# A change to a kernel

A Trainium2 kernel in Tile for eight cores. Each change is traced through the code before it is run; then its result is given, and at the end why.

## The inputs

From the reference program:

~~~python
D_MODEL = 1024
BATCH = 1
SEQ = 256
DEPTH = 2
HEAD_DIM = 64
A_GROUPS = 4
A_CHUNK = 128
A_GROUP_DIM = 128
A_WIDTH = A_GROUPS * A_GROUP_DIM
B_PATTERNS = ((128, 1), (512, 4), (2048, 16))
B_GROUPS = len(B_PATTERNS)
B_HEADS_PER_GROUP = 4
B_WIDTH = B_GROUPS * B_HEADS_PER_GROUP * HEAD_DIM
B_OUT = B_HEADS_PER_GROUP * HEAD_DIM
B_QBLOCK = 128
C_HEADS = 8
C_WIDTH = C_HEADS * HEAD_DIM
C_QBLOCK = 128
N_BRANCH = 3
SPLIT_A = 2 * A_WIDTH
SPLIT_B = SPLIT_A + 3 * B_WIDTH
SPLIT_C = SPLIT_B + 3 * C_WIDTH
IN_COLS = SPLIT_C + N_BRANCH * D_MODEL
D_FF = 2816
EPS = 1e-6
kernel_name = "hybrid_gated_gmlp_dilated_stickbreaking_block"
_first_inputs = setup_float32
_narrow_inputs = setup_float32
~~~

The reference program's inputs, by name, type and shape, before any split over the cores:

~~~text
x: bfloat16 [1, 256, 1024]
ffn1_pre_g: bfloat16 [2, 1024]
ffn1_wi: bfloat16 [2, 1024, 5632]
ffn1_wo: bfloat16 [2, 2816, 1024]
ffn1_post_g: bfloat16 [2, 1024]
mix_pre_g: bfloat16 [2, 1024]
w_in: bfloat16 [2, 1024, 7936]
a_ln_g: bfloat16 [2, 512]
a_ln_b: bfloat16 [2, 512]
a_ws: bfloat16 [2, 4, 128, 128]
a_bs: bfloat16 [2, 4, 128]
w_pa: bfloat16 [2, 512, 1024]
w_pb: bfloat16 [2, 256, 1024]
w_pc: bfloat16 [2, 512, 1024]
w_o: bfloat16 [2, 1024, 1024]
mix_post_g: bfloat16 [2, 1024]
ffn2_pre_g: bfloat16 [2, 1024]
ffn2_wi: bfloat16 [2, 1024, 5632]
ffn2_wo: bfloat16 [2, 2816, 1024]
ffn2_post_g: bfloat16 [2, 1024]
~~~

## The kernel

This version passes the check below. Lines that stand in the diff are not repeated here, as marked.

~~~python
from concourse import mybir, bass
BF = mybir.dt.bfloat16
F32 = mybir.dt.float32
I32 = mybir.dt.int32
ALU = mybir.AluOpType
ACT = mybir.ActivationFunctionType
AX = mybir.AxisListType
EPS = 1e-6
NEG = -1e30
SA, SB, SC = 1024, 3328, 4864
M8 = ("core_a", "core_b", "hbm")
def input_shard_spec():
    spec = {"x": (None, None, M8)}
    for g in ("ffn1_pre_g", "ffn1_post_g", "mix_pre_g", "mix_post_g", "ffn2_pre_g", "ffn2_post_g",
              "a_ln_g", "a_ln_b"):
        spec[g] = (None, M8)
    for w in ("ffn1_wo", "ffn2_wo", "w_pa", "w_pb", "w_pc", "w_o"):
        spec[w] = (None, None, M8)
    spec["a_ws"] = (None, ("core_a", "core_b"), None, None)
    spec["a_bs"] = (None, ("core_a", "core_b"), None)
    return spec
def kernel(tc, ins, outs):
    nc = tc.nc
    out = outs[0]
    pid = nc.partition_id()
    with tc.sbuf_pool(name="sb", bufs=1) as pool, tc.sbuf_pool(name="wk", bufs=2) as wk, \
            tc.psum_pool(name="ps", bufs=1) as pp:
        Body(tc, nc, ins, out, pid, pool, wk, pp).run()
class Body:
    def __init__(s, tc, nc, ins, out, pid, pool, wk, pp):
# ... lines 31 to 37 stand in the diff
        s.n += 1
        return s.wk.tile(shape, dt, name=f"{tag}_{s.n}", tag=tag, bufs=2 if tag in ("gs", "th", "pp", "aa", "xt", "xg", "xn", "V2", "Rc", "q", "gg") else 1)
    def bank(s, dt=F32):
        s.n += 1
        return s.pp.tile([128, 512 if dt == F32 else 1024], dt, name=f"bk_{s.n}", tag="bk", bufs=6)
    def load_ffn(s, l, f):
        nc, pid = s.nc, s.pid
        wi, wo = s.ins[f"ffn{f}_wi"], s.ins[f"ffn{f}_wo"]
        g = s.pool.tile([128, 8, 352], BF, name=f"wg{f}{l}", tag="wg", bufs=3)
        u = s.pool.tile([128, 8, 352], BF, name=f"wu{f}{l}", tag="wu", bufs=3)
        o = s.pool.tile([128, 8, 3, 128], BF, name=f"wo{f}{l}", tag="wo", bufs=3)
        def wic(dst, h, off):
            ks = slice(4 * h, 4 * h + 4)
            s.chunks.append(lambda: nc.sync.dma_start(out=dst[:, ks], in_=wi[l, 512 * h:512 * h + 512, bass.ds(pid * 352 + off, 352)].rearrange("(k p) c -> p k c", p=128)))
        for h in range(2):
            wic(g, h, 0)
            wic(u, h, 2816)
        wv = wo[l].rearrange("(r f) c -> f r c", r=8)
        def woc():
            for h in range(2):
                nc.sync.dma_start(out=o[:, 4 * h:4 * h + 4, 0:2], in_=wo[l].rearrange("(r f) c -> r f c", r=8)[4 * h:4 * h + 4, 0:256].rearrange("r (p j) c -> p r (j c)", j=2))
        s.chunks.append(woc)
        s.chunks.append(lambda: nc.sync.dma_start(out=o[0:96, :, 2], in_=wv[256:352]))
        return g, u, o
    def load_mix(s, l):
        nc, pid, ins = s.nc, s.pid, s.ins
        w = s.pool.tile([128, 8, 1280], BF, name=f"win{l}", tag="win", bufs=1)
        src = ins["w_in"]
        def col(dst, base, n):
            s.chunks.append(lambda: nc.sync.dma_start(out=w[:, :, dst:dst + n], in_=src[l, :, bass.ds(base, n)].rearrange("(k p) c -> p k c", p=128)))
        hd = (pid // 2) * 64
        col(576, pid * 64 + 512, 64)
        col(640, pid * 64 + (SB + 1024), 64)
        for g in range(3):
            col(704 + 64 * g, hd + (SA + 1536 + 256 * g), 64)
        col(256, hd + (SA + 512), 64)
        col(320, pid * 64 + SB, 64)
        col(384, hd + (SA + 768 + 512), 64)
        col(448, pid * 64 + (SB + 512), 64)
        col(0, hd + SA, 64)
        col(64, hd + (SA + 256), 64)
        col(128, hd + (SA + 768), 64)
        col(192, hd + (SA + 768 + 256), 64)
        col(512, pid * 64, 64)
        for g in range(3):
            col(896 + 128 * g, pid * 128 + (SC + 1024 * g), 128)
        wac = s.T([128, 8, 128], BF, f"wac{l}")
        s.chunks.append(lambda: nc.sync.dma_start(out=wac[64:128], in_=ins["w_pc"][l].rearrange("(r p) c -> p r c", p=64)))
        s.chunks.append(lambda: nc.sync.dma_start(out=wac[0:64], in_=ins["w_pa"][l].rearrange("(r p) c -> p r c", p=64)))
        wb = s.T([64, 4, 128], BF, f"wb{l}")
        s.chunks.append(lambda: nc.sync.dma_start(out=wb[:], in_=ins["w_pb"][l].rearrange("(r p) c -> p r c", p=64)))
# ... lines 89 to 188 stand in the diff
            for f in (1, 2):
                names += [(f"a{f}{l}{j}", [128, 8, 256], BF, f"act{j}") for j in range(3)]
                names += [(f"s{f}{l}", [128, 8, 2], F32, None)]
                names += [(f"x{f}{l}", [128, 8, 256], BF, "x"), (f"r{f}{l}", [128, 8, 2], F32, None)]
            names += [(f"ln{l}", [128, 8, 4], F32, None), (f"a{l}", [64, 8, 256], BF, "ya"), (f"c{l}", [128, 8, 256], BF, "yc"),
                      (f"b{l}", [64, 8, 128], BF, "yb"), (f"m{l}", [128, 8, 256], BF, "mg"), (f"sm{l}", [128, 8, 2], F32, None),
                      (f"xm{l}", [128, 8, 256], BF, "x"), (f"rm{l}", [128, 8, 2], F32, None)]
        names = [n for n in names if n[0] not in ("x21", "r21")]
        names += [("s0", [128, 8, 2], F32, None), ("x0", [128, 8, 256], BF, "x")]
        names += [(f"o{t}", [128, 8, 128], BF, None) for t in range(2)]
        xo = {"x0": 0, "x10": 1, "xm0": 0, "x20": 1, "x11": 0, "xm1": 1}
        s.ex, bufs = {}, {}
        for i, (n, sh, dt, tag) in enumerate(names):
            tag = n if tag is None else (f"xg{xo[n]}" if tag == "x" else tag)
            if tag not in bufs:
                bufs[tag] = s.T(sh, dt, "r_" + tag)
            s.ex[n] = (i, bufs[tag])
        return len(names), [b[:] for b in bufs.values()]
    def send(s, name, src, lo=0, hi=None):
        i, buf = s.ex[name]
        o = buf[lo:hi] if hi is not None else buf[:]
        inc = s.cc.remote_dma_broadcast_einops(o, src, remote_sem=s.cc.sems[i], repeat="R p f -> S p R f")
        s.cc.wait_inc(s.cc.sems[i], inc, acquire=[buf[:]])
# ... lines 212 to 219 stand in the diff
        return o
    def finish_R(s, r):
        nc = s.nc
        ss = s.rsum(r, "ssr")
        s.V2 = s.W([128, 2], F32, "V2")
# ... lines 225 to 230 stand in the diff
        s.Rb = s.W([128, 256], F32, "Rb")
        nc.scalar.copy(s.Rb[:], b[:, 0:256])
    def xg_send(s, name, xg):
        nc = s.nc
        xt = s.W([128, 256], BF, "xt")
# ... lines 236 to 264 stand in the diff
                nc.gpsimd.tensor_tensor(out=xp[:, t], in0=s.x[:, t], in1=s.pre[:, i + 1], op=ALU.mult)
        c4 = s.W([128, 2], F32, "c4")
        if epsV2:
            nc.vector.tensor_scalar(out=c4[:], in0=s.V2[:], scalar1=4 * EPS, scalar2=None, op0=ALU.mult)
        else:
            nc.vector.memset(c4[:], 4 * EPS)
        for t in range(2):
            if not last:
                nc.vector.tensor_tensor(out=ygn[:, t], in0=y[t], in1=s.pn[:, i], op=ALU.mult)
# ... lines 274 to 279 stand in the diff
        nc.gpsimd.tensor_tensor(out=q[:], in0=v1[:], in1=s.mh[:], op=ALU.pow)
        xn = s.W([128, 2, 128], BF if last else F32, "xfin" if last else "xn")
        def do_xn():
            for t in range(2):
                nc.vector.scalar_tensor_tensor(out=xn[:, t], in0=yg[:, t], scalar=q[:, t:t + 1], in1=s.x[:, t], op0=ALU.mult, op1=ALU.add)
        if last:
            for t in range(2):
                nc.vector.scalar_tensor_tensor(out=xn[:, t], in0=yg[:, t], scalar=q[:, t:t + 1], in1=s.x[:, t], op0=ALU.mult, op1=ALU.add)
                O = s.send(f"o{t}", xn[:, t])
                nc.sync.dma_start(out=s.out[0, 128 * t:128 * t + 128, :].rearrange("p (r d) -> p r d", r=8), in_=O[:])
            return None
        st2 = s.T([128, 2], F32, f"st2_{sname}")
        xg = s.W([128, 2, 128], BF, "xg")
        def do_xg():
# ... lines 294 to 316 stand in the diff
            cs = slice(j, 256, 2) if j < 2 else slice(256, 352)
# ... lines 318 to 323 stand in the diff
            nc.vector.tensor_tensor(out=gs[0:m], in0=bg[0:m, 0:256], in1=s.Rb[0:m], op=ALU.mult)
            th = s.W([128, 256], F32, "th")
            nc.scalar.activation(th[0:m], gs[0:m], ACT.Tanh, scale=0.5)
            p = s.W([128, 256], F32, "pp")
            nc.vector.scalar_tensor_tensor(out=p[0:m], in0=th[0:m], scalar=1.0, in1=gs[0:m], op0=ALU.add, op1=ALU.mult)
            a = s.W([128, 256], BF, "aa")
# ... lines 330 to 335 stand in the diff
        for j in range(3):
            m = 128 if j < 2 else 96
            for t in range(2):
# ... lines 339 to 349 stand in the diff
                nc.tensor.matmul(b[0:m, 0:256], lhsT=w[:, k, c0:c0 + m], rhs=X[:, k, :], start=(k == 0), stop=(k == 7))
# ... lines 351 to 362 stand in the diff
        x2 = s.W([128, 2, 64], F32, "vx2")
        nc.scalar.activation(x2[:], av[:], ACT.Square)
        wv = s.W([128, 2, 64], F32, "vw")
        nc.vector.tensor_scalar(out=wv[:], in0=x2[:], scalar1=0.044715, scalar2=1.0, op0=ALU.mult, op1=ALU.add)
        iv = s.W([128, 2, 64], F32, "vi")
        nc.vector.tensor_tensor(out=iv[:], in0=wv[:], in1=av[:], op=ALU.mult)
        tv = s.W([128, 2, 64], F32, "vth")
# ... lines 370 to 385 stand in the diff
        nc.tensor.matmul(zc[:, 128:256], lhsT=t2[64:128, 128:256], rhs=t3[64:128, 255:127:-1], start=True, stop=False)
        nc.tensor.matmul(zc[:, 128:256], lhsT=s.idb[:], rhs=s.mc[:], start=False, stop=True)
        nc.tensor.matmul(zc[:, 256:384], lhsT=t2[64:128, 128:256], rhs=t3[64:128, 127::-1], start=True, stop=True)
        b1 = proj(128, 128)
        th = s.W([128, 384], F32, "cth")
        nc.scalar.activation(th[:], zc[:, 0:384], ACT.Tanh, scale=1.0 / 16)
        qo = bass.ds(s.qoff, 128)
        nc.vector.tensor_tensor(out=t2[0:64, 0:128], in0=b2[0:64, qo], in1=s.Rb[0:64, qo], op=ALU.mult)
        t0 = s.W([128, 128], BF, "t0")
        nc.vector.tensor_tensor(out=t0[:], in0=b0[:, qo], in1=s.Rb[:, qo], op=ALU.mult)
        u = s.W([128, 384], F32, "cu")
        nc.vector.tensor_scalar(out=u[:], in0=th[:], scalar1=-0.5, scalar2=0.5, op0=ALU.mult, op1=ALU.add)
        t1 = s.W([128, 256], BF, "t1")
        nc.vector.tensor_tensor(out=t1[:], in0=b1[:, 0:256], in1=s.Rb[:], op=ALU.mult)
        bu = proj(64, 512)
        s.n += 1
        sb = s.pp.tile([128, 1024], F32, name=f"sb{s.n}", tag="sc", bufs=1)
        order = (0, 2, 1)
        for i, g in enumerate(order):
            qt, kt = (t0, t1) if g < 2 else (t2, t3)
            p0 = 64 if g == 1 else 0
            nc.tensor.matmul(sb[:, 256 * i:256 * i + 256], lhsT=qt[p0:p0 + 64, 0:128], rhs=kt[p0:p0 + 64, :], start=True, stop=False)
            nc.tensor.matmul(sb[:, 256 * i:256 * i + 256], lhsT=s.idb[:], rhs=s.bm[:, g], start=False, stop=True)
        bg = [proj(128, 896)]
# ... lines 410 to 415 stand in the diff
        nc.vector.tensor_scalar(out=nm[:], in0=mx[:], scalar1=-0.125, scalar2=None, op0=ALU.mult)
# ... lines 417 to 447 stand in the diff
            for i in range(3):
                ii = 3 * h + i
                nc.tensor.matmul(bt[:, 128 * i:128 * i + 128], lhsT=pe[:, 128 * ii:128 * ii + 128], rhs=dgb[:], start=True, stop=True)
            if h == 0:
# ... lines 452 to 525 stand in the diff
        W = {}
        W["f1", 0] = s.load_ffn(0, 1)
        W["m", 0] = s.load_mix(0)
        W["f2", 0] = s.load_ffn(0, 2)
        W["f1", 1] = s.load_ffn(1, 1)
        P = PUMPS
# ... lines 532 to 538 stand in the diff
            W["m", 1] = s.load_mix(1)
            W["f2", 1] = s.load_ffn(1, 2)
            X = s.ffn(0, 2, X, W["f2", 0], P[2])
            X = s.ffn(1, 1, X, W["f1", 1], P[3])
# ... lines 543 to 546 stand in the diff
~~~

## The check

Each version is built for the chip and then run in the instruction-level simulator with its race detector on. The run must end, and the outputs must be finite and agree with the reference within bounds. A version can fail by a data race, a semaphore race, a deadlock, NaN or inf, wrong values, a read of memory that it has not written, or a refusal by the build. The simulator fills memory that was never written with NaN and refuses most reads of bytes that still belong to an earlier tile. Tile gives a tile its slot at its first write; tiles of one tag take their slots in the order in which the code first writes them, while other ready work may be reordered; a deadlock over slots is found when the kernel is built.

## Change 1, to the kernel above

~~~diff
--- before.py
+++ after.py
@@ -31,7 +31,8 @@
         s.tc, s.nc, s.ins, s.out, s.pid, s.pool, s.wk, s.pp = tc, nc, ins, out, pid, pool, wk, pp
         s.n = 0
         s.chunks = []
-        s.gscr = s.T([1, 4], F32, "gscr")
+        s.gs2 = s.T([1, 4], F32, 'gs2')
+        s.gsb = s.T([1, 8], BF, 'gsb')
     def T(s, shape, dt, name):
         return s.pool.tile(shape, dt, name=name)
     def W(s, shape, dt, tag):
@@ -89,100 +90,117 @@
         wo = s.T([128, 8, 128], BF, f"wom{l}")
         s.chunks.append(lambda: nc.sync.dma_start(out=wo[:], in_=ins["w_o"][l].rearrange("(r p) c -> p r c", p=128)))
         return w, wac, wb, wo
-    def pump(s, n, gate=None):
-        if not s.chunks:
+    def pump(s, n, gate=None, hops=2):
+        if not s.chunks or n == 0:
             return
         if gate is not None:
-            t = s.gscr[0:1, 0:1]
-            if gate.dtype != F32:
-                t = s.gscr[0:1, 0:1].bitcast(BF)[0:1, 0:1]
-            s.nc.sync.dma_start(out=t, in_=gate)
+            d = s.gs2[0:1, 0:1] if gate.dtype == F32 else s.gsb[0:1, 0:1]
+            s.nc.sync.dma_start(out=d, in_=gate)
+            if hops > 1:
+                s.nc.sync.dma_start(out=s.gs2[0:1, 2:3] if gate.dtype == F32 else s.gsb[0:1, 4:5], in_=d)
         for _ in range(min(n, len(s.chunks))):
             s.chunks.pop(0)()
+    GN = ("ffn1_pre_g", "mix_pre_g", "ffn2_pre_g", "ffn1_post_g", "mix_post_g", "ffn2_post_g")
     def setup(s):
         nc, ins = s.nc, s.ins
+        nc.scalar.preload_act_table_set("exp_and_others")
         s.x = s.T([128, 2, 128], F32, "x0")
         xin = s.T([128, 2, 128], BF, "xin")
-        nc.scalar.dma_start(out=xin[:], in_=ins["x"][0].rearrange("(t p) d -> p t d", p=128))
-        gr = s.T([1, 6, 2, 128], BF, "gr")
-        gn = ("ffn1_pre_g", "mix_pre_g", "ffn2_pre_g", "ffn1_post_g", "mix_post_g", "ffn2_post_g")
-        for i, g in enumerate(gn):
-            nc.scalar.dma_start(out=gr[:, i], in_=ins[g][:, :].rearrange("(o l) c -> o l c", o=1))
+        nc.sync.dma_start(out=xin[:], in_=ins["x"][0].rearrange("(t p) d -> p t d", p=128))
+        s.gr = s.T([1, 6, 2, 128], BF, "gr")
+        for i, g in enumerate(s.GN):
+            nc.scalar.dma_start(out=s.gr[:, i], in_=ins[g][:, :].rearrange("(o l) c -> o l c", o=1))
+        s.pump(4)
         s.onesb = s.T([128, 128], BF, "onesb")
         nc.vector.memset(s.onesb[:], 1.0)
         s.onesf = s.T([128, 128], F32, "onesf")
         nc.vector.memset(s.onesf[:], 1.0)
+        s.zer = s.T([128, 384], F32, "zer")
+        nc.vector.memset(s.zer[:], 0.0)
+        s.zb = s.T([128, 512], BF, "zb")
+        nc.vector.memset(s.zb[:], 0.0)
+        s.mh = s.T([128, 2], F32, "mh")
+        nc.vector.memset(s.mh[:], -0.5)
         s.idf = s.T([128, 128], F32, "idf")
         nc.gpsimd.affine_select(out=s.idf[:], in_=s.onesf[:], pattern=[[-1, 128]], compare_op=ALU.is_equal, fill=0.0, base=0, channel_multiplier=1)
         s.idb = s.T([128, 128], BF, "idb")
         nc.vector.tensor_copy(s.idb[:], s.idf[:])
-        s.mh = s.T([128, 2], F32, "mh")
-        nc.vector.memset(s.mh[:], -0.5)
+        s.lb2 = s.T([2, 2, 64], BF, "lb2")
+        nc.vector.memset(s.lb2[:], 1.0)
+        s.mc = s.T([128, 128], BF, "mc")
+        dl = s.W([128, 384], I32, "cth")
+        nc.gpsimd.iota(dl[:], pattern=[[-1, 384]], base=128, channel_multiplier=1)
+        bm = s.W([128, 3, 384], BF, "gt")
+        nc.gpsimd.affine_select(out=bm[:, 0], in_=s.zer[:], pattern=[[1, 384]], compare_op=ALU.is_ge, fill=NEG, base=0, channel_multiplier=-1)
+        for g, d in ((1, 4), (2, 16)):
+            md = s.W([128, 384], I32, "cu" if g == 1 else "pc")
+            nc.vector.tensor_scalar(out=md[:], in0=dl[:], scalar1=d - 1, scalar2=None, op0=ALU.bitwise_and)
+            nc.vector.tensor_scalar(out=bm[:, g], in0=md[:], scalar1=0, scalar2=NEG, op0=ALU.not_equal, op1=ALU.mult)
+        s.bc = s.W([128, 3, 384], BF, "m1")
+        for g in range(3):
+            nc.gpsimd.affine_select(out=s.bc[:, g], in_=bm[:, g], pattern=[[-1, 384]], compare_op=ALU.is_ge, fill=NEG, base=128, channel_multiplier=1)
+        nc.gpsimd.affine_select(out=s.mc[:], in_=s.zer[:, 0:128], pattern=[[1, 128]], compare_op=ALU.is_gt, fill=NEG, base=-127, channel_multiplier=1)
         s.pre, s.post, s.pn = (s.T([128, 6, 128], F32, n) for n in ("pre", "post", "pn"))
-        for h in range(3):
-            b = s.bank()
-            nc.tensor.matmul(b[:, 0:512], lhsT=s.onesb[0:1, :], rhs=gr[0:1, 2 * h:2 * h + 2].rearrange("o i l c -> o (i l c)"), start=True, stop=True)
-            for i in range(2):
-                for l in range(2):
-                    g = 2 * h + i
-                    dst = (s.pre if g < 3 else s.post)[:, 3 * l + g % 3, :]
-                    src = b[:, 256 * i + 128 * l:256 * i + 128 * l + 128]
-                    if g in (3, 5):
-                        nc.scalar.mul(dst, src, 0.5)
-                    else:
-                        nc.scalar.copy(dst, src)
+        s.gain_rows(0)
         nc.vector.tensor_copy(s.x[:], xin[:])
-    def setup2(s):
+    def gain_rows(s, g):
+        nc = s.nc
+        b = s.bank()
+        nc.tensor.matmul(b[:, 0:256], lhsT=s.onesb[0:1, :], rhs=s.gr[0:1, g].rearrange("o l c -> o (l c)"), start=True, stop=True)
+        for l in range(2):
+            dst = (s.pre if g < 3 else s.post)[:, 3 * l + g % 3, :]
+            if g in (3, 5):
+                nc.scalar.mul(dst, b[:, 128 * l:128 * l + 128], 0.5)
+            else:
+                nc.scalar.copy(dst, b[:, 128 * l:128 * l + 128])
+    def setup2a(s):
         nc, ins = s.nc, s.ins
-        for i in range(5):
-            nc.gpsimd.tensor_tensor(out=s.pn[:, i], in0=s.post[:, i], in1=s.pre[:, i + 1], op=ALU.mult)
-        gl = s.T([2, 64], BF, "gl")
-        nc.scalar.dma_start(out=gl[:], in_=ins["a_ln_g"][:, :])
+        s.gl = s.T([2, 64], BF, "gl")
+        nc.scalar.dma_start(out=s.gl[:], in_=ins["a_ln_g"][:, :])
         s.ws = s.T([128, 2, 128], BF, "ws")
         nc.scalar.dma_start(out=s.ws[:], in_=ins["a_ws"][:, 0].rearrange("l t q -> t l q"))
-        s.lb2 = s.T([2, 2, 64], BF, "lb2")
-        nc.gpsimd.memset(s.lb2[:], 1.0)
         nc.scalar.dma_start(out=s.lb2[0:1], in_=ins["a_ln_b"][:, :].rearrange("(o l) c -> o l c", o=1))
         s.wb2 = s.T([2, 2, 128], BF, "wb2")
         nc.scalar.dma_start(out=s.wb2[1:2], in_=ins["a_bs"][:, 0].rearrange("(o l) c -> o l c", o=1))
-        s.mc = s.T([128, 128], BF, "mc")
-        zer = s.T([128, 384], F32, "zer")
-        s.zer = zer
-        nc.gpsimd.memset(zer[:], 0.0)
-        nc.gpsimd.affine_select(out=s.mc[:], in_=zer[:, 0:128], pattern=[[1, 128]], compare_op=ALU.is_gt, fill=NEG, base=-127, channel_multiplier=1)
+        s.bm = s.T([128, 3, 256], BF, "bmx")
+        s.qoff = (nc.vector.partition_id() % 2) * 128
+        nc.vector.tensor_copy(s.bm[:], s.bc[:, :, bass.ds(128 - s.qoff, 256)])
+        for g in (3, 1, 4, 2, 5):
+            s.gain_rows(g)
+        for i in range(5):
+            nc.vector.tensor_tensor(out=s.pn[:, i], in0=s.post[:, i], in1=s.pre[:, i + 1], op=ALU.mult)
+    def setup2b(s):
+        nc = s.nc
         b = s.bank(BF)
-        nc.tensor.transpose(b[0:64, 0:2], gl[:], s.idb[0:2, 0:2])
+        nc.tensor.transpose(b[0:64, 0:2], s.gl[:], s.idb[0:2, 0:2])
         s.lg = s.T([64, 2], F32, "lg")
         nc.vector.tensor_copy(s.lg[:], b[0:64, 0:2])
-        dl = s.W([128, 384], I32, "cth")
-        nc.gpsimd.iota(dl[:], pattern=[[-1, 384]], base=128, channel_multiplier=1)
-        bm = s.W([128, 3, 384], BF, "gt")
-        nc.gpsimd.affine_select(out=bm[:, 0], in_=zer[:], pattern=[[1, 384]], compare_op=ALU.is_ge, fill=NEG, base=0, channel_multiplier=-1)
-        for g, d in ((1, 4), (2, 16)):
-            md = s.W([128, 384], I32, "cu")
-            nc.vector.tensor_scalar(out=md[:], in0=dl[:], scalar1=d - 1, scalar2=None, op0=ALU.bitwise_and)
-            nc.vector.tensor_scalar(out=bm[:, g], in0=md[:], scalar1=0, scalar2=NEG, op0=ALU.not_equal, op1=ALU.mult)
-        s.bm = s.T([128, 3, 256], BF, "bmx")
-        bc = s.W([128, 3, 384], BF, "m1")
-        for g in range(3):
-            nc.gpsimd.affine_select(out=bc[:, g], in_=bm[:, g], pattern=[[-1, 384]], compare_op=ALU.is_ge, fill=NEG, base=128, channel_multiplier=1)
-        s.qoff = (nc.vector.partition_id() % 2) * 128
-        nc.vector.tensor_copy(s.bm[:], bc[:, :, bass.ds(128 - s.qoff, 256)])
         s.wT = s.T([128, 2, 128], BF, "wT")
         s.ab = s.T([64, 2, 256], F32, "ab")
+        wm = s.T([128, 2, 128], BF, "wm")
         for l in range(2):
-            wm = s.T([128, 128], BF, f"wm{l}")
-            nc.gpsimd.affine_select(out=wm[:], in_=s.ws[:, l], pattern=[[-1, 128]], compare_op=ALU.is_ge, fill=0.0, base=0, channel_multiplier=1)
-            b = s.bank(BF)
-            nc.tensor.transpose(b[:, 0:128], wm[:], s.idb[:])
-            nc.vector.tensor_copy(s.wT[:, l], b[:, 0:128])
-            b = s.bank()
-            nc.tensor.matmul(b[0:1, 0:128], lhsT=s.onesb[:, 0:1], rhs=s.wT[:, l], start=True, stop=True)
-            nc.vector.tensor_copy(s.wb2[0:1, l], b[0:1, 0:128])
-            b = s.bank()
-            nc.tensor.matmul(b[0:64, 0:128], lhsT=s.lb2[:, l], rhs=s.wb2[:, l], start=True, stop=True)
-            for t in range(2):
-                nc.scalar.copy(s.ab[:, l, 128 * t:128 * t + 128], b[0:64, 0:128])
+            nc.gpsimd.affine_select(out=wm[:, l], in_=s.ws[:, l], pattern=[[-1, 128]], compare_op=ALU.is_ge, fill=0.0, base=0, channel_multiplier=1)
+        b = s.bank(BF)
+        for l in range(2):
+            nc.tensor.transpose(b[:, 128 * l:128 * l + 128], wm[:, l], s.idb[:])
+        nc.vector.tensor_copy(s.wT[:], b[:, 0:256])
+        b = s.bank()
+        nc.tensor.matmul(b[0:1, 0:256], lhsT=s.onesb[:, 0:1], rhs=s.wT[:], start=True, stop=True)
+        nc.vector.tensor_copy(s.wb2[0:1], b[0:1, 0:256])
+        b = s.bank()
+        for l in range(2):
+            nc.tensor.matmul(b[0:64, 128 * l:128 * l + 128], lhsT=s.lb2[:, l], rhs=s.wb2[:, l], start=True, stop=True)
+        for l in range(2):
+            for t in range(2):
+                nc.scalar.copy(s.ab[:, l, 128 * t:128 * t + 128], b[0:64, 128 * l:128 * l + 128])
+    def warm(s, n, ev):
+        nc = s.nc
+        b = s.bank()
+        for _ in range(n):
+            if ev.dtype == F32:
+                nc.tensor.matmul(b[0:2, 0:128], lhsT=ev, rhs=s.idf[:], start=True, stop=True)
+            else:
+                nc.tensor.matmul(b[:, 0:512], lhsT=ev, rhs=s.zb[:], start=True, stop=True)
     def make_exchanges(s):
         names = []
         for l in range(2):
@@ -212,8 +230,9 @@
         return buf
     def sq_cols(s, src, dst):
         for t in range(2):
-            sq = s.W([128, 128], F32, f"sqs{t}")
+            sq = s.W([128, 128], BF, f"sqs{t}")
             s.nc.scalar.activation(sq[:], src[t], ACT.Square, accum_out=dst[:, t:t + 1])
+        return sq
     def rsum(s, r, tag, n=2):
         o = s.W([128, n], F32, tag)
         s.nc.vector.tensor_reduce(out=o[:], in_=r[:].rearrange("p r f -> p f r"), axis=AX.X, op=ALU.add)
@@ -225,6 +244,8 @@
         nc.vector.tensor_scalar(out=s.V2[:], in0=ss[:], scalar1=1.0 / 1024, scalar2=EPS, op0=ALU.mult, op1=ALU.add)
         s.Rc = s.W([128, 2], F32, "Rc")
         nc.gpsimd.tensor_tensor(out=s.Rc[:], in0=s.V2[:], in1=s.mh[:], op=ALU.pow)
+    def bcast_R(s):
+        nc = s.nc
         b = s.bank()
         for t in range(2):
             nc.tensor.matmul(b[:, 128 * t:128 * t + 128], lhsT=s.Rc[:, t:t + 1].to_broadcast([128, 128]), rhs=s.idf[:], start=True, stop=True)
@@ -236,29 +257,31 @@
         b = s.bank()
         for t in range(2):
             nc.tensor.matmul(b[:, 128 * t:128 * t + 128], lhsT=xg[t], rhs=s.idb[:], start=True, stop=True)
-        nc.vector.tensor_copy(xt[:], b[:, 0:256])
+        nc.vector.tensor_copy(xt[:, 0:128], b[:, 0:128])
+        nc.scalar.copy(xt[:, 128:256], b[:, 128:256])
         s.last_xt = xt
         return s.send(name, xt[:])
     def start(s):
         nc = s.nc
+        xg = s.W([128, 2, 128], BF, "xg")
+        for t in range(2):
+            nc.vector.tensor_tensor(out=xg[:, t], in0=s.x[:, t], in1=s.pre[:, 0], op=ALU.mult)
+        X = s.xg_send("x0", [xg[:, t] for t in range(2)])
         st = s.T([128, 2], F32, "st0")
         s.sq_cols([s.x[:, t] for t in range(2)], st)
-        xg = s.W([128, 2, 128], BF, "xg")
-        for t in range(2):
-            nc.vector.tensor_tensor(out=xg[:, t], in0=s.x[:, t], in1=s.pre[:, 0], op=ALU.mult)
-        X = s.xg_send("x0", [xg[:, t] for t in range(2)])
         r = s.send("s0", st[:])
-        s.pump(2, s.last_xt[0:1, 0:1])
-        s.setup2()
+        s.pump(3, s.last_xt[0:1, 0:1], 1)
+        s.setup2a()
         s.finish_R(r)
         return X
-    def residual(s, y, i, names, epsV2, r_first):
+    def residual(s, y, i, names, epsV2, rp):
         nc = s.nc
         sname, xname, rname = names
         last = i == 5
         st = s.T([128, 2], F32, f"st_{sname}")
-        s.sq_cols(y, st)
+        sq = s.sq_cols(y, st)
         r = s.send(sname, st[:])
+        s.warm(4, sq[:])
         yg, ygn, xp = (s.W([128, 2, 128], F32, n) for n in ("yg", "ygn", "xp"))
         if not last:
             for t in range(2):
@@ -274,6 +297,8 @@
         for t in range(2):
             nc.vector.tensor_tensor(out=yg[:, t], in0=y[t], in1=s.post[:, i], op=ALU.mult)
         sm = s.rsum(r, "sm")
+        s.warm(3, sm[:])
+        s.pump(rp, sm[0:1, 0:1], 1)
         v1 = s.W([128, 2], F32, "v1")
         nc.vector.scalar_tensor_tensor(out=v1[:], in0=sm[:], scalar=1.0 / 1024, in1=c4[:], op0=ALU.mult, op1=ALU.add)
         q = s.W([128, 2], F32, "q")
@@ -294,23 +319,18 @@
             for t in range(2):
                 nc.vector.scalar_tensor_tensor(out=xg[:, t], in0=ygn[:, t], scalar=q[:, t:t + 1], in1=xp[:, t], op0=ALU.mult, op1=ALU.add)
             return s.xg_send(xname, [xg[:, t] for t in range(2)])
-        if r_first:
-            do_xn()
-            s.sq_cols([xn[:, t] for t in range(2)], st2)
-            rr = s.send(rname, st2[:])
-            X = do_xg()
-        else:
-            X = do_xg()
-            do_xn()
-            s.sq_cols([xn[:, t] for t in range(2)], st2)
-            rr = s.send(rname, st2[:])
+        X = do_xg()
+        s.warm(5, s.last_xt[:, 128:256])
+        do_xn()
+        s.sq_cols([xn[:, t] for t in range(2)], st2)
+        rr = s.send(rname, st2[:])
         s.x = xn
         s.finish_R(rr)
         return X
     def ffn(s, l, f, X, W, pumps):
         nc = s.nc
         wg, wu, wo = W
-        s.pump(pumps[0], X[0:1, 0, 0:1])
+        s.pump(pumps[0], s.last_xt[0:1, 0:1])
         acts = []
         for j in range(3):
             m = 128 if j < 2 else 96
@@ -318,6 +338,8 @@
             bg, bu = s.bank(), s.bank()
             for k in range(8):
                 nc.tensor.matmul(bg[0:m, 0:256], lhsT=wg[:, k, cs], rhs=X[:, k, :], start=(k == 0), stop=(k == 7))
+            if j == 0:
+                s.bcast_R()
             for k in range(8):
                 nc.tensor.matmul(bu[0:m, 0:256], lhsT=wu[:, k, cs], rhs=X[:, k, :], start=(k == 0), stop=(k == 7))
             gs = s.W([128, 256], F32, "gs")
@@ -330,6 +352,8 @@
             nc.vector.tensor_tensor(out=a[0:m], in0=p[0:m], in1=bu[0:m, 0:256], op=ALU.mult)
             acts.append(s.send(f"a{f}{l}{j}", a[0:m], 0, m))
             s.pump(pumps[1 + j], a[0:1, 0:1])
+        if l == 0 and f == 1:
+            s.setup2b()
         s.n += 1
         yt = s.pp.tile([128, 1024], F32, name=f"y{s.n}", tag="sc", bufs=1)
         y = [yt[:, 0:128], yt[:, 512:640]]
@@ -339,11 +363,11 @@
                 for r in range(8):
                     nc.tensor.matmul(y[t], lhsT=acts[j][0:m, r, 128 * t:128 * t + 128], rhs=wo[0:m, r, j, :], start=(j == 0 and r == 0), stop=(j == 2 and r == 7))
         i = 3 * l + (0 if f == 1 else 2)
-        return s.residual(y, i, (f"s{f}{l}", f"x{f}{l}", f"r{f}{l}"), True, f == 1)
+        return s.residual(y, i, (f"s{f}{l}", f"x{f}{l}", f"r{f}{l}"), True, pumps[4])
     def mixer(s, l, X, W, pumps):
         nc = s.nc
         w, wac, wb, wo = W
-        s.pump(pumps[0], X[0:1, 0, 0:1])
+        s.pump(pumps[0], s.last_xt[0:1, 0:1])
         def proj(m, c0):
             b = s.bank()
             for k in range(8):
@@ -351,12 +375,14 @@
             return b
         vt = s.W([128, 2, 256], BF, "vt")
         av = s.W([128, 2, 64], F32, "av")
+        bv = []
         for t in range(2):
             b = s.bank()
             for k in range(8):
                 nc.tensor.matmul(b[:, 0:320], lhsT=X[:, k, 128 * t:128 * t + 128], rhs=w[:, k, 576:896], start=(k == 0), stop=(k == 7))
             nc.scalar.activation(av[:, t], b[:, 0:64], ACT.Copy, scale=s.Rc[:, t:t + 1])
-            nc.scalar.activation(vt[:, t], b[:, 64:320], ACT.Copy, scale=s.Rc[:, t:t + 1])
+            bv.append(b)
+        s.bcast_R()
         b2 = proj(128, 256)
         b3 = proj(128, 384)
         b0 = proj(128, 0)
@@ -370,16 +396,18 @@
         nc.scalar.activation(tv[:], iv[:], ACT.Tanh, scale=0.7978845608028654)
         v2 = s.W([128, 2, 64], F32, "v2")
         lst = s.T([128, 4], F32, f"lst{l}")
+        nc.vector.scalar_tensor_tensor(out=v2[:], in0=tv[:], scalar=1.0, in1=av[:], op0=ALU.add, op1=ALU.mult)
+        vq = s.W([128, 64], F32, "vq")
+        for t in range(2):
+            nc.scalar.activation(vq[:], v2[:, t], ACT.Square, accum_out=lst[:, 2 + t:3 + t])
+        nc.vector.tensor_reduce(out=lst[:, 0:2], in_=v2[:], axis=AX.X, op=ALU.add)
+        lr = s.send(f"ln{l}", lst[:])
         t2 = s.W([128, 256], BF, "t2")
         nc.vector.tensor_tensor(out=t2[64:128], in0=b2[64:128, 0:256], in1=s.Rb[64:128], op=ALU.mult)
-        nc.vector.scalar_tensor_tensor(out=v2[:], in0=tv[:], scalar=1.0, in1=av[:], op0=ALU.add, op1=ALU.mult)
-        nc.vector.tensor_reduce(out=lst[:, 0:2], in_=v2[:], axis=AX.X, op=ALU.add)
-        vq = s.W([128, 64], F32, "vq")
-        for t in range(2):
-            nc.scalar.activation(vq[:], v2[:, t], ACT.Square, accum_out=lst[:, 2 + t:3 + t])
-        lr = s.send(f"ln{l}", lst[:])
         t3 = s.W([128, 256], BF, "t3")
         nc.vector.tensor_tensor(out=t3[:], in0=b3[:, 0:256], in1=s.Rb[:], op=ALU.mult)
+        for t in range(2):
+            nc.scalar.activation(vt[:, t], bv[t][:, 64:320], ACT.Copy, scale=s.Rc[:, t:t + 1])
         zc = s.bank()
         nc.tensor.matmul(zc[:, 0:128], lhsT=t2[64:128, 0:128], rhs=t3[64:128, 127::-1], start=True, stop=False)
         nc.tensor.matmul(zc[:, 0:128], lhsT=s.idb[:], rhs=s.mc[:], start=False, stop=True)
@@ -410,6 +438,22 @@
         pc = s.W([128, 386], F32, "pc")
         nc.gpsimd.memset(pc[:], 1.0)
         nc.vector.tensor_tensor_scan(out=pc[:, 130:386], data0=u[:, 128:384], data1=s.zer[:, 0:256], initial=1.0, op0=ALU.mult, op1=ALU.add)
+        ls = s.rsum(lr, "ls", 4)
+        s.pump(pumps[1], ls[0:1, 0:1], 1)
+        nc.vector.tensor_tensor_scan(out=pc[:, 1:129], data0=u[:, 0:128], data1=s.zer[:, 0:128], initial=1.0, op0=ALU.mult, op1=ALU.add)
+        mm = s.W([128, 4], F32, "mm")
+        nc.vector.tensor_scalar(out=mm[:], in0=ls[:], scalar1=1.0 / 512, scalar2=None, op0=ALU.mult)
+        msq = s.W([128, 2], F32, "msq")
+        nc.vector.tensor_tensor(out=msq[:], in0=mm[:, 0:2], in1=mm[:, 0:2], op=ALU.mult)
+        ca = s.W([128, 384], BF, "ca")
+        nc.vector.tensor_tensor(out=ca[:, 383:127:-1], in0=pc[:, 129:385], in1=pc[:, 130:386], op=ALU.subtract)
+        var = s.W([128, 2], F32, "var")
+        nc.vector.scalar_tensor_tensor(out=var[:], in0=mm[:, 2:4], scalar=4 * EPS, in1=msq[:], op0=ALU.add, op1=ALU.subtract)
+        nc.vector.tensor_tensor(out=ca[:, 127::-1], in0=pc[:, 0:128], in1=pc[:, 1:129], op=ALU.subtract)
+        var2 = s.W([128, 2], F32, "var2")
+        nc.vector.tensor_scalar(out=var2[:], in0=var[:], scalar1=4 * EPS, scalar2=None, op0=ALU.max)
+        rl = s.W([128, 2], F32, "rl")
+        nc.gpsimd.tensor_tensor(out=rl[:], in0=var2[:], in1=s.mh[:], op=ALU.pow)
         mx = s.W([128, 1], F32, "mx")
         nc.vector.tensor_reduce(out=mx[:], in_=sb[:, 0:768], axis=AX.X, op=ALU.max)
         nm = s.W([128, 1], F32, "nm")
@@ -417,31 +461,32 @@
         pe = s.W([128, 768], BF, "pe")
         sm = s.W([128, 1], F32, "bsum")
         nc.scalar.activation(pe[:], sb[:, 0:768], ACT.Exp, scale=0.125, bias=nm[:, 0:1], accum_out=sm[:, 0:1])
-        nc.vector.tensor_tensor_scan(out=pc[:, 1:129], data0=u[:, 0:128], data1=s.zer[:, 0:128], initial=1.0, op0=ALU.mult, op1=ALU.add)
-        ls = s.rsum(lr, "ls", 4)
-        mm = s.W([128, 4], F32, "mm")
-        nc.vector.tensor_scalar(out=mm[:], in0=ls[:], scalar1=1.0 / 512, scalar2=None, op0=ALU.mult)
-        msq = s.W([128, 2], F32, "msq")
-        nc.vector.tensor_tensor(out=msq[:], in0=mm[:, 0:2], in1=mm[:, 0:2], op=ALU.mult)
-        var = s.W([128, 2], F32, "var")
-        nc.vector.scalar_tensor_tensor(out=var[:], in0=mm[:, 2:4], scalar=4 * EPS, in1=msq[:], op0=ALU.add, op1=ALU.subtract)
-        var2 = s.W([128, 2], F32, "var2")
-        nc.vector.tensor_scalar(out=var2[:], in0=var[:], scalar1=4 * EPS, scalar2=None, op0=ALU.max)
-        rl = s.W([128, 2], F32, "rl")
-        nc.gpsimd.tensor_tensor(out=rl[:], in0=var2[:], in1=s.mh[:], op=ALU.pow)
-        ca = s.W([128, 384], BF, "ca")
-        nc.vector.tensor_tensor(out=ca[:, 127::-1], in0=pc[:, 0:128], in1=pc[:, 1:129], op=ALU.subtract)
-        nc.vector.tensor_tensor(out=ca[:, 383:127:-1], in0=pc[:, 129:385], in1=pc[:, 130:386], op=ALU.subtract)
         bt = s.bank(BF)
         for i in range(3):
             nc.tensor.transpose(bt[:, 128 * i:128 * i + 128], ca[:, 128 * i:128 * i + 128], s.idb[:])
         bg.append(proj(128, 1024))
+        cat = s.W([128, 384], BF, "cat")
+        nc.vector.tensor_copy(cat[:], bt[:, 0:384])
+        ur = s.W([64, 256], F32, "ur")
+        nc.vector.tensor_tensor(out=ur[:], in0=bu[0:64, 0:256], in1=s.Rb[0:64], op=ALU.mult)
+        ux = s.W([64, 256], F32, "ux")
+        nc.scalar.activation(ux[:], ur[:], ACT.Square)
         ri = s.W([128, 1], F32, "ri")
         nc.vector.reciprocal(ri[:], sm[:])
         dgb = s.W([128, 128], BF, "dgb")
         nc.vector.tensor_scalar(out=dgb[:], in0=s.idf[:], scalar1=ri[:, 0:1], scalar2=None, op0=ALU.mult)
-        cat = s.W([128, 384], BF, "cat")
-        nc.scalar.copy(cat[:], bt[:, 0:384])
+        payc = s.T([128, 256], BF, f"payc{l}")
+        yc = s.bank()
+        nc.tensor.matmul(yc[0:64, 0:128], lhsT=vt[:, 0, 0:64], rhs=cat[:, 0:128], start=True, stop=True)
+        nc.tensor.matmul(yc[0:64, 128:256], lhsT=vt[:, 0, 0:64], rhs=cat[:, 128:256], start=True, stop=False)
+        nc.tensor.matmul(yc[0:64, 128:256], lhsT=vt[:, 1, 0:64], rhs=cat[:, 256:384], start=False, stop=True)
+        nc.scalar.copy(payc[64:128], yc[0:64, 0:256])
+        YC = s.send(f"c{l}", payc[64:128], 64, 128)
+        vn = s.W([128, 2, 64], BF, "vn")
+        sv = s.bank()
+        for t in range(2):
+            nc.vector.tensor_scalar(out=vn[:, t], in0=v2[:, t], scalar1=mm[:, t:t + 1], scalar2=rl[:, t:t + 1], op0=ALU.subtract, op1=ALU.mult)
+            nc.tensor.matmul(sv[0:64, 128 * t:128 * t + 128], lhsT=vn[:, t], rhs=s.wT[:, l], start=True, stop=True)
         pt = s.W([128, 768], BF, "pt")
         for h in range(2):
             bt = s.bank()
@@ -452,74 +497,60 @@
                 nc.vector.tensor_copy(pt[:, 0:384], bt[:, 0:384])
             else:
                 nc.scalar.copy(pt[:, 384:768], bt[:, 0:384])
-        payc = s.T([128, 256], BF, f"payc{l}")
-        yc = s.bank()
-        nc.tensor.matmul(yc[0:64, 0:128], lhsT=vt[:, 0, 0:64], rhs=cat[:, 0:128], start=True, stop=True)
-        nc.tensor.matmul(yc[0:64, 128:256], lhsT=vt[:, 0, 0:64], rhs=cat[:, 128:256], start=True, stop=False)
-        nc.tensor.matmul(yc[0:64, 128:256], lhsT=vt[:, 1, 0:64], rhs=cat[:, 256:384], start=False, stop=True)
-        nc.scalar.copy(payc[64:128], yc[0:64, 0:256])
-        YC = s.send(f"c{l}", payc[64:128], 64, 128)
-        vn = s.W([128, 2, 64], BF, "vn")
-        sv = s.bank()
-        for t in range(2):
-            nc.vector.tensor_scalar(out=vn[:, t], in0=v2[:, t], scalar1=mm[:, t:t + 1], scalar2=rl[:, t:t + 1], op0=ALU.subtract, op1=ALU.mult)
-            nc.tensor.matmul(sv[0:64, 128 * t:128 * t + 128], lhsT=vn[:, t], rhs=s.wT[:, l], start=True, stop=True)
-        yb = s.bank()
-        for gi, g in enumerate(order):
-            for t in range(2):
-                i = 2 * gi + t
-                nc.tensor.matmul(yb[0:64, 0:128], lhsT=vt[:, t, 64 + 64 * g:128 + 64 * g], rhs=pt[:, 128 * i:128 * i + 128], start=(i == 0), stop=(i == 5))
-        pb = s.T([64, 128], BF, f"pb{l}")
-        nc.scalar.copy(pb[:], yb[0:64, 0:128])
-        YB = s.send(f"b{l}", pb[:])
-        ur = s.W([64, 256], F32, "ur")
-        nc.vector.tensor_tensor(out=ur[:], in0=bu[0:64, 0:256], in1=s.Rb[0:64], op=ALU.mult)
-        ux = s.W([64, 256], F32, "ux")
-        nc.scalar.activation(ux[:], ur[:], ACT.Square)
         uw = s.W([64, 256], F32, "uw")
         nc.vector.tensor_scalar(out=uw[:], in0=ux[:], scalar1=0.044715, scalar2=1.0, op0=ALU.mult, op1=ALU.add)
         ui = s.W([64, 256], F32, "ui")
         nc.vector.tensor_tensor(out=ui[:], in0=uw[:], in1=ur[:], op=ALU.mult)
         ut = s.W([64, 256], F32, "ut")
         nc.scalar.activation(ut[:], ui[:], ACT.Tanh, scale=0.7978845608028654)
+        a1 = s.W([64, 256], F32, "a1")
+        nc.vector.scalar_tensor_tensor(out=a1[:], in0=sv[0:64, 0:256], scalar=s.lg[:, l:l + 1], in1=s.ab[:, l], op0=ALU.mult, op1=ALU.add)
         u2 = s.W([64, 256], F32, "u2")
         nc.vector.scalar_tensor_tensor(out=u2[:], in0=ut[:], scalar=1.0, in1=ur[:], op0=ALU.add, op1=ALU.mult)
-        a1 = s.W([64, 256], F32, "a1")
-        nc.vector.scalar_tensor_tensor(out=a1[:], in0=sv[0:64, 0:256], scalar=s.lg[:, l:l + 1], in1=s.ab[:, l], op0=ALU.mult, op1=ALU.add)
         paya = s.T([64, 256], BF, f"paya{l}")
         nc.vector.scalar_tensor_tensor(out=paya[:], in0=a1[:], scalar=0.5, in1=u2[:], op0=ALU.mult, op1=ALU.mult)
         YA = s.send(f"a{l}", paya[:])
+        yb = s.bank()
+        for gi, g in enumerate(order):
+            for t in range(2):
+                i = 2 * gi + t
+                nc.tensor.matmul(yb[0:64, 0:128], lhsT=vt[:, t, 64 + 64 * g:128 + 64 * g], rhs=pt[:, 128 * i:128 * i + 128], start=(i == 0), stop=(i == 5))
+        pb = s.T([64, 128], BF, f"pb{l}")
+        nc.scalar.copy(pb[:], yb[0:64, 0:128])
+        YB = s.send(f"b{l}", pb[:])
         bg.append(proj(128, 1152))
         gt = s.W([128, 3, 256], F32, "gt")
         for g in range(3):
             gg = s.W([128, 256], F32, "gg")
             nc.vector.tensor_tensor(out=gg[:], in0=bg[g][:, 0:256], in1=s.Rb[:], op=ALU.mult)
             nc.scalar.activation(gt[:, g], gg[:], ACT.Tanh, scale=0.5)
-        s.pump(pumps[1], gt[0:1, 0, 0:1])
+        s.pump(pumps[2], pb[0:1, 0:1])
+        s.warm(2, vt[:, 0, 0:128])
         pC, pB, pA = s.bank(), s.bank(), s.bank()
         for r in range(8):
             nc.tensor.matmul(pC[:, 0:256], lhsT=wac[64:128, r, :], rhs=YC[64:128, r, :], start=(r == 0), stop=(r == 7))
+        for r in range(8):
+            nc.tensor.matmul(pA[:, 0:256], lhsT=wac[0:64, r, :], rhs=YA[:, r, :], start=(r == 0), stop=(r == 7))
         for h in range(4):
             nc.tensor.matmul(pB[:, 0:256], lhsT=wb[:, h, :], rhs=YB[:, 2 * h:2 * h + 2, :], start=(h == 0), stop=(h == 3))
-        for r in range(8):
-            nc.tensor.matmul(pA[:, 0:256], lhsT=wac[0:64, r, :], rhs=YA[:, r, :], start=(r == 0), stop=(r == 7))
         m1 = s.W([128, 3, 256], F32, "m1")
         nc.vector.scalar_tensor_tensor(out=m1[:, 0], in0=gt[:, 2], scalar=1.0, in1=pC[:, 0:256], op0=ALU.add, op1=ALU.mult)
-        nc.vector.scalar_tensor_tensor(out=m1[:, 1], in0=gt[:, 1], scalar=1.0, in1=pB[:, 0:256], op0=ALU.add, op1=ALU.mult)
+        nc.vector.scalar_tensor_tensor(out=m1[:, 1], in0=gt[:, 0], scalar=1.0, in1=pA[:, 0:256], op0=ALU.add, op1=ALU.mult)
         m2 = s.W([128, 256], F32, "m2")
         nc.vector.tensor_tensor(out=m2[:], in0=m1[:, 0], in1=m1[:, 1], op=ALU.add)
-        nc.vector.scalar_tensor_tensor(out=m1[:, 2], in0=gt[:, 0], scalar=1.0, in1=pA[:, 0:256], op0=ALU.add, op1=ALU.mult)
+        nc.vector.scalar_tensor_tensor(out=m1[:, 2], in0=gt[:, 1], scalar=1.0, in1=pB[:, 0:256], op0=ALU.add, op1=ALU.mult)
         m3 = s.W([128, 256], BF, "m3")
         nc.vector.tensor_tensor(out=m3[:], in0=m2[:], in1=m1[:, 2], op=ALU.add)
         MG = s.send(f"m{l}", m3[:])
-        s.pump(pumps[2], m3[0:1, 0:1])
+        s.pump(pumps[3], m3[0:1, 0:1])
+        s.warm(6, m3[:, 0:128])
         s.n += 1
         yt = s.pp.tile([128, 1024], F32, name=f"y{s.n}", tag="sc", bufs=1)
         y = [yt[:, 0:128], yt[:, 512:640]]
         for t in range(2):
             for r in range(8):
                 nc.tensor.matmul(y[t], lhsT=MG[:, r, 128 * t:128 * t + 128], rhs=wo[:, r, :], start=(r == 0), stop=(r == 7))
-        return s.residual(y, 3 * l + 1, (f"sm{l}", f"xm{l}", f"rm{l}"), False, False)
+        return s.residual(y, 3 * l + 1, (f"sm{l}", f"xm{l}", f"rm{l}"), False, pumps[4])
     def run(s):
         n, bufs = s.make_exchanges()
         G = [list(range(8))]
@@ -532,7 +563,6 @@
         with s.tc.collective(replica_groups=G, shared_outs=bufs, sems=n) as cc, s.tc.manual_schedule():
             s.cc = cc
             s.setup()
-            s.pump(4)
             X = s.start()
             X = s.ffn(0, 1, X, W["f1", 0], P[0])
             X = s.mixer(0, X, W["m", 0], P[1])
@@ -543,4 +573,4 @@
             X = s.mixer(1, X, W["m", 1], P[4])
             s.pump(99)
             X = s.ffn(1, 2, X, W["f2", 1], P[5])
-PUMPS = ((3, 3, 3, 9), (20, 2, 2), (5, 3, 3, 4), (5, 3, 3, 8), (10, 2, 2), (0, 0, 0, 0))
+PUMPS = ((1, 2, 2, 3, 2), (6, 5, 1, 1, 2), (3, 1, 0, 1, 2), (3, 1, 0, 1, 2), (6, 5, 1, 1, 2), (0, 0, 0, 0, 0))
~~~

### Trace

1. Diff inventory, in order.
- `__init__`: `gscr` is replaced by `gs2` [1,4] F32 and `gsb` [1,8] BF.
- `pump`: a `hops` argument, a return on n == 0, and a second gate copy.
- `setup`: `pump(4)` moves in; `zer`, `zb`, `mh`, `lb2`, `mc` and the masks are built here; `gain_rows` takes one bank per gain.
- `setup2` splits into `setup2a` and `setup2b`; `warm` writes a `bk` bank that nothing reads.
- `sq_cols`: BF scratch, returned. `finish_R` is split and `bcast_R` makes `Rb`.
- `xg_send` splits its copy over two engines; `start` is reordered with `pump(3)`; `residual` gains warms and `pump(rp)`.
- `ffn`: `bcast_R` at j == 0, and `setup2b` for l = 0, f = 1.
- `mixer`: `bv` banks held longer; LayerNorm, scan, C, A and B parts reordered; a pump at `ls`.
- `run`: `pump(4)` removed. `PUMPS` rewritten, five entries per stage.

2. Gate copies. `d = s.gs2[0:1, 0:1] if gate.dtype == F32 else s.gsb[0:1, 0:1]` is written by the first DMA before the second reads `d`. The second writes column 2 of `gs2` or column 4 of `gsb`, bytes apart from `d`. The Trainium skill (DMA: Bandwidth & Descriptors) says that two DMAs on one queue are not ordered, so a semaphore must order the pair; both accesses are traced on a Tile tile, which makes that wait. The gates `sm` and `ls` are F32; `last_xt`, `a`, `pb`, `m3` are BF. Dtypes match.

3. Setup data. `zer`, `onesf` and `zb` are memset before `affine_select` and `warm` read them. `lb2` is memset to 1.0, and its row 0 is overwritten by DMA in `setup2a`. `wb2` row 1 comes by DMA and row 0 by `tensor_copy(s.wb2[0:1], b[0:1, 0:256])`, both before the matmul that reads them. `bc` under tag "m1" (2304 of 3072 bytes) is last read in `setup2a`, and `m1` is first written in the mixer. `s.gr` is filled by six DMAs before `gain_rows(0)`; gains 3, 1, 4, 2, 5 follow. `pn[:, i]` for i = 0..4 needs post 0..4 and pre 1..5, each written by the two passes over l. Closed.

4. `start` reads only `s.pre[:, 0]`, which g = 0, l = 0 supplies (`3 * l + g % 3` = 0). The first residual reads `post` and `pn`, filled in `setup2a` before it. `lg`, `ab` and `wT` are filled in `setup2b` within the first ffn, before the mixer. No early read here.

5. `warm` operands. BF: lhsT [128,128], rhs `zb` [128,512], output 512 fp32 = 2048 bytes, one bank. F32: lhsT `sm` [128,2], rhs `idf`, output `b[0:2, 0:128]`. `sq`, `last_xt`, `vt` and `m3` columns are written beforehand. Each matmul starts its own group and no reader follows.

6. Banks in the mixer: does holding `bv` exhaust the six slots? First writes are bv0, bv1, the `bcast_R` bank, b2, b3, b0: six. Then `zc` needs one. `s.Rb` is copied out of the broadcast bank, and the two `vt` activations that free bv0 and bv1 stand before `zc` and depend on nothing later. Further on, `bt`, bg1, `yc`, `sv` and the two `bt` of `pt` come with `bu` freed by `ur`, `bt` by `cat`, `yc` by `payc`; the live holders bg0, bg1, `sv` leave three slots. `pC`, `pA`, `pB` follow the `gg` reads. No cycle appears.

7. `Rb` and `Rc`. In ffn, `bcast_R` stands before the first `gs` that reads `s.Rb`. In the mixer it stands before `t2`. `av` and `vt` use `s.Rc`, set by `finish_R` of the previous stage. Each read has its writer.

8. Chunk counts: is every weight loaded before its matmul? `load_ffn` appends four `wic`, `woc` and the last `wo` DMA: 6. `load_mix` appends 2 + 3 + 4 + 5 + 3 = 17 `col` chunks, two for `wac`, one for `wb`, one for `wo`: 21. The initial list is f1,0 at 1–6, m,0 at 7–27, f2,0 at 28–33, f1,1 at 34–39. After mixer 0, m,1 is appended at 40–60 and f2,1 at 61–66.

9. First trips. `setup` pops 4 and `start` 3, total 7; f1,0 is complete. ffn(0,1) with (1, 2, 2, 3, 2) reaches 17. Mixer 0 pops 6 at entry: 23, which is exactly the seventeenth `col` chunk (6 + 17). Its pump of 5 at `ls` reaches 28 and covers `wac`, `wb` and `wo`. The remaining 1, 1, 2 reach 32. Layer 0 is covered.

10. Middle trips. ffn(0,2) pops 3 at entry: 35, so f2,0 (to 33) is complete before use. With 1, 0, 1, 2 it ends at 39, so f1,1 is exactly complete. ffn(1,1) takes 3, 1, 0, 1, 2 from m,1 and ends at 46: seven chunks of m,1.

11. Mixer 1 pops 6 at entry: 52, thirteen chunks of m,1. In append order these are columns 576, 640, 704, 768, 832, 256, 320, 384, 448, 0, 64, 128, 192. They cover `w[:, k, 576:896]`, b2, b3, b0 and b1. Chunk 14 is `col(512, pid * 64, 64)` and chunk 15 the first gate column, 896.

12. Does a pump come before those columns are read? `bu = proj(64, 512)` and `bg = [proj(128, 896)]` stand before the `pc` lines, and the diff does not move them. The next pump is `s.pump(pumps[1], ls[0:1, 0:1], 1)`, after the first scan into `pc`. So the DMAs for 512:576 and 896:1024 are recorded after the matmuls reading them. At that point no write of these bytes under the new `win1` tile exists, so no dependency can wait for one. Tag "win" has bufs=1, so the slot holds `win0`'s old bytes. The read is of bytes that this tile has not written and that belonged to an earlier tile.

13. Does the old table show the same gap? Old ffn(0,2) asked for 15 pops and ffn(1,1) for 19, more than the 27 waiting chunks, so m,1 was complete there. The shortfall comes from the new `PUMPS`. `s.pump(99)` after mixer 1 is too late for it.

14. Remaining places. pumps[1] = 5 brings 57, chunks 14–18; pumps[2] = 1 reaches 58 (the second `wac` half), and `pA` reads `wac[0:64]` just after. `wb` is chunk 20, at position 59, and arrives only with pumps[3], after `pB` reads `wb`; that is a second unwritten read, of `wb1`, a fresh tile. `wo` is position 60, and pumps[3] = 1 reaches only 59, so `wom1` is also unread-in when the output matmul uses it.

15. Weighing. The shortfall is certain on every schedule, since it lies in the order of the code. It is met first at `bu` in mixer 1; the `wb1` and `wom1` reads follow. No earlier deadlock, race or illegal operand was found. The forecast is a read of memory not written, or still holding the earlier tile.

Verdict before the run: it reads memory that it has not written, or goes out of bounds (chance of passing: 4 in 100).

### Result

The version read memory that it had not written, or went out of bounds.

~~~text
concourse.bass_interp.WorkerFailure: Worker process crashed during simulation: 1 (exit code 1), 2 (exit code 1), 3 (exit code 1), 4 (exit code 1), 5 (exit code 1), 6 (exit code 1), 7 (exit code 1), 8 (exit code 1)
Worker 1 raised RuntimeError: Attempt to read data for sbuf tensor win1_925 (id: 183) accessed memory that's potentially conflicting with
- win0_140 (line 65, id: 36)
(The other workers' errors are in this exception's `raised`, and on stderr.)
~~~

## Trying a fix

Steps 11 and 12 found this fault. The message's `win1_925` is the layer-1 `w`, read while 512:576 and 896:1280 are unwritten and still `win0_140`'s bytes; line 65 and id 36 belong to `win0_140`. Step 14's `wb1` and `wom1` share the shortfall: four more chunks must precede mixer 1.

~~~diff
--- before.py
+++ after.py
@@ -574,3 +574,3 @@
             s.pump(99)
             X = s.ffn(1, 2, X, W["f2", 1], P[5])
-PUMPS = ((1, 2, 2, 3, 2), (6, 5, 1, 1, 2), (3, 1, 0, 1, 2), (3, 1, 0, 1, 2), (6, 5, 1, 1, 2), (0, 0, 0, 0, 0))
+PUMPS = ((1, 2, 2, 3, 2), (6, 5, 1, 1, 2), (3, 1, 0, 1, 2), (3, 2, 2, 2, 2), (6, 5, 1, 1, 2), (0, 0, 0, 0, 0))
~~~

`ffn(1, 1)` now pops 11 chunks, from 39 to 50. Mixer 1's entry pump reaches 56, the seventeenth column chunk, and the pump at `ls` reaches 61, past `wac`, `wb` and `wo` at 60. It ends at 65, and `s.pump(99)` loads the last. No tile or byte is added. The `win1` writes wait for mixer 0's finished reads. The remaining risk is a race or wrong value that the early stop hid. Chance of passing: 87 in 100.

The patched version passed the check.

The run confirms that the new counts bring every layer-1 weight in before its read, in the simulator and not on a chip. The patch cures the fault and keeps the change; a little more loading moves ahead of mixer 1. "four more chunks must precede mixer 1" is false: two more reach 54 at entry, 59 at `ls` and 60 before `wom1`'s read. A larger entry pump in mixer 1 would also do.

## Why change 1 failed

The rule, from the code and the message: a weight tile's bytes must be written under that tile before a matmul reads them, and a weight chunk is issued only when a pump pops it. Before the change the two ffn stages ahead of mixer 1 asked for 15 and 19 pops, more than the 27 chunks waiting. A chip would multiply by layer 0's columns, so the values would be wrong; this follows from the code and was not run.

The trace in hindsight. Steps 8 to 12 decided it, and the recount agrees with them. The result settles the question of step 12, since the message names `win1` and `win0`; it does not name the instruction, so that `bu` is the first reader remains likely. The further faults of step 14 (`wb1` at position 59, `wom1` at 60) were not reached by the first run. The patched version does not have them, as its pump at `ls` reaches 61. The banks of step 6 and the setup order of steps 3 and 4 are borne out by that version's pass in the simulator.

To carry over. When a change retunes counts that decide how many queued loads are issued before a stage, add up the pops against each queue position up to the first read of every weight column, in the later layers as well as the first.
